# A change to a kernel

A Trainium2 kernel in raw Bass. Each change is traced through the code before it is run; then its result is given, and at the end why.

## The inputs

From the reference program:

~~~python
D_MODEL = 1024
BATCH = 1
SEQ = 256
DEPTH = 2
BLOCK = 128
HEAD_DIM = 64
N_HEADS_FOX = 16
N_HEADS_DIL = 16
WIDTH_FOX = N_HEADS_FOX * HEAD_DIM
WIDTH_DIL = N_HEADS_DIL * HEAD_DIM
DIL_PATTERNS = ((128, 1), (512, 4), (2048, 16))
N_HEADS_RET = 4
RET_QK_DIM = 256
RET_V_DIM = 512
RET_CHUNK = 128
ROT_BASE = 10000.0
EPS = 1e-6
NEG = -1e30
N_EVEN = (DEPTH + 1) // 2
N_ODD = DEPTH // 2
EVEN_IN = 4 * WIDTH_FOX + N_HEADS_FOX + 4 * WIDTH_DIL
EVEN_MIX = WIDTH_FOX + WIDTH_DIL
ODD_IN = 2 * N_HEADS_RET * RET_QK_DIM + 2 * N_HEADS_RET * RET_V_DIM
ODD_MIX = N_HEADS_RET * RET_V_DIM
f32 = jnp.float32
DEPTH_2 = 1
MIX_WIDTH = D_MODEL
SSM_WIDTH = MIX_WIDTH // 2
SSM_GROUP = 16
SSM_GROUPS = SSM_WIDTH // SSM_GROUP
SSM_STATE = 64
ATTN_WIDTH = MIX_WIDTH - SSM_WIDTH
N_Q_HEADS = ATTN_WIDTH // HEAD_DIM
N_KV_HEADS = 2
Q_PER_KV = N_Q_HEADS // N_KV_HEADS
KV_WIDTH = N_KV_HEADS * HEAD_DIM
IN_WIDTH = SSM_WIDTH + ATTN_WIDTH + 2 * KV_WIDTH
WINDOW = 128
NORM_EPS = 1e-6
def setup_inputs(seed=0):
    out = dict(first_inputs(seed))
    for name, value in second_inputs(seed + 1).items():
        if name != "x":
            out[name + "_2"] = value
    return out
def setup_inputs(seed=0):
    import zlib
    import numpy as np
    out = dict(_drawn_inputs(seed))
    spreads = {}
    factors = {'even_norm': 4.076,
     'ssm_lambda_re_2': 200.0,
     'b_glu_2': 5.949,
     'attn_sinks_2': 4.355,
     'odd_norm': 8.0,
     'ssm_lambda_im_2': 34.712,
     'ssm_log_dt_2': 36.872,
     'ssm_b_re_2': 47.72,
     'ssm_b_im_2': 48.4,
     'ssm_c_re_2': 48.368,
     'ssm_c_im_2': 48.184}
    for name, (base, spread) in spreads.items():
        noise = np.random.default_rng([zlib.crc32(name.encode()), seed]).standard_normal(out[name].shape)
        drawn = base * np.exp(spread * noise) if base else spread * noise
        out[name] = __import__('jax').numpy.asarray(drawn.astype(out[name].dtype))
    for name, factor in factors.items():
        out[name] = (out[name] * factor).astype(out[name].dtype)
    return out
~~~

## The kernel

This version passes the check below. Parts that the changes do not touch are left out, as marked.

~~~python
from contextlib import ExitStack
import numpy as np
import concourse.bass as bass
from concourse import mybir
F32 = mybir.dt.float32
F32R = mybir.dt.float32r
I32 = mybir.dt.int32
ACT = mybir.ActivationFunctionType
ALU = mybir.AluOpType
P = 128
S = 256
NB = S // P
D = 1024
KD = D // P
HD = 64
FOX_H = DIL_H = 16
# ... lines 17 to 19 left out
ST = SSM_G * SSM_N // P
# ... lines 21 to 23 left out
KF = DFF // P
ROPE_HALF = 8
EPS = 1e-6
# ... lines 27 to 39 stand in the diff
HALVED = 2
TOGETHER = (("ga", 0), ("ga", 1), ("gb", 0))
SUMS_AT = 10
# ... lines 43 to 49 left out
def constant_tables():
# ... lines 51 to 58 left out
    half = RET_QK // 2
# ... lines 60 to 68 left out
    return {
        "ident": f(np.eye(P)), "neg_bias": f(neg_bias), "rot": f(rot), "decay": f(decay),
# ... lines 71 to 102 left out
def build(nc, t):
# ... lines 104 to 109 left out
    with ExitStack() as ctx:
        sem = lambda name: ctx.enter_context(nc.semaphore(name))
        sb = lambda name, shape, dt=F32: ctx.enter_context(nc.sbuf_tensor(name, shape, dt))
        stage = sb("stage", [P, RING, UNIT])
        w_hi = sb("w_hi", [P, RING, UNIT], F32R)
        w_lo = sb("w_lo", [P, RING, UNIT], F32R)
        x = sb("x", [P, NB, D])
        act_t = sb("act_t", [P, 16, S], F32R)
        prob_slots = sb("prob_slots", [P, SLOTS, 384])
        prob, prob_t = prob_slots[:, 0:3, :], prob_slots[:, 3:5, :]
        big = sb("big", [P, 8192])
        forget_bias = big[:, 0:4096].rearrange("p (h k) -> p h k", h=FOX_H)
        forget_bias0 = big[:, 4096:6144].rearrange("p (h k) -> p h k", h=FOX_H)
# ... lines 123 to 126 left out
        mixed = sb("mixed", [P, NB, D])
# ... lines 128 to 133 left out
        c_both = sb("c_both", [P, 2, CT * P])
        c_pow[0] = c_both
        fade = c_both[:, :, :].rearrange("p c n -> p (c n)").rearrange("p (t n) -> p t n", t=ST)
        lag = sb("lag", [P, STEP, CT, P])
        row_a, row_b = sb("row_a", [P, D]), sb("row_b", [P, D])
        ident = sb("ident", [P, P])
        neg_bias = sb("neg_bias", [P, 3, S])
        rot = sb("rot", [P, 2, S])
        steps = sb("steps", [P, NC])
        inv_freq = sb("inv_freq", [P, ROPE_HALF])
        N_ROWS = 5 * KD + 3 * CT + 2 * ST
        col = sb("col", [P, N_ROWS])
# ... lines 146 to 150 left out
        sumsq, sumsq_b, rstd = sb("sumsq", [P, 18]), sb("sumsq_b", [P, 18]), sb("rstd", [P, 18])
        rstd_in, rstd_in_q = sb("rstd_in", [P, NB]), sb("rstd_in_q", [P, NB])
        rstd_mean = sumsq_b[:, 14:16]
        ones, diag = sb("ones", [P, P]), sb("diag", [P, NB, P])
# ... lines 155 to 162 stand in the diff
        cum_t = sb("cum_t", [FOX_H, S])
        N_HEADS = FOX_H + DIL_H + SINK_H
        neg_max, den, inv_den = sb("neg_max", [P, NB, N_HEADS]), sb("den", [P, NB, N_HEADS]), sb("inv_den", [P, NB, N_HEADS])
        sink, neg_sink, sink_exp = sb("sink", [P, SINK_H]), sb("neg_sink", [P, SINK_H]), sb("sink_exp", [P, NB, SINK_H])
        log_dt = sb("log_dt", [P, SSM_G])
        pos_i, pos = sb("pos_i", [P, NB], I32), sb("pos", [P, NB])
        NA = ST + NB * ROPE_HALF
        sm = {n: sb("sm_" + n, [P, NA]) for n in ("ang", "k", "r", "sin", "cos", "abs")}
        sp = {n: sb("sp_" + n, [P, ST]) for n in ("lre", "ldt", "dt", "mdt", "mag", "ar", "am", "ai", "fade", "den", "t", "fr", "fi", "hi", "lo")}
        stats, mean_var, ret_rstd = sb("stats", [P, NB, 6]), sb("mean_var", [P, RET_H, NB, 2]), sb("ret_rstd", [P, RET_H, NB])
        WORK = 12288
        free = -((nc.sbuf_base + 31) // 32 * 32) % P
        if free:
            sb("free", [P, free // 4])
        sb("work", [P, WORK])
        work_from = nc.sbuf_base - 4 * WORK
# ... lines 179 to 184 stand in the diff
        b_tmp = [over("b_tmp0", 10752, [P, ST, SSM_C]), over("b_tmp1", 11008, [P, ST, SSM_C])]
        pow_tmp_early = over("pow_tmp_early", 10240, [P, 2, 512])
        x_turned, x_square = over("x_turned", 0, [P, KD, S]), over("x_square", 2048, [P, KD // 2, 2, S])
        y_lo = over("y_lo", 0, [P, 16, S], F32R)
        q1, k1 = over("q1", 0, [P, RET_H, 2, S]), over("k1", 2048, [P, RET_H, 2, S])
        v1, gate1 = over("v1", 4096, [P, NB, 2048]), over("gate1", 8192, [P, NB, 2048])
        ret_hi = over("ret_hi", 4096, [P, 2, RET_H, 2, S], F32R)
        u_p = over("u_p", 0, [P, CT, STEP, NC])
        qkv = over("qkv", 1024, [P, NB, SINK_H + 3 * KV_H, HD])
        K_AT, V_AT = SINK_H, SINK_H + 2 * KV_H
        q_t, k_t = over("q_t", 3072, [P, 4, S]), over("k_t", 4096, [P, KV_H, S])
        inv_t, y_t, y_sq = over("inv_t", 3072, [P, 4, S]), over("y_t", 4608, [P, 4, S]), over("y_sq", 0, [P, 4, S])
        inv_wide = over("inv_wide", 0, [P, 2, NB, 4 * HD])
        gelu_hi, gelu_lo = over("gelu_hi", 5632, [P, CT, S], F32R), over("gelu_lo", 6656, [P, CT, S], F32R)
        ssm_a, ssm_b = over("ssm_a", 8192, [P, CT, 2, 4, NC]), over("ssm_b", 10240, [P, CT, 2, 4, NC])
        y_ssm = [ssm_b[:, ct, 0].rearrange("p q n -> p (q n)") for ct in range(CT)]
        ssm_out, gate_z = over("ssm_out", 1024, [P, NB, 512]), over("gate_z", 2048, [P, NB, 512])
        gained = over("gained", 8192, [P, NB, 512])
        rope_tmp = over("rope_tmp", 7168, [P, 768])
        ff_hi, ff_lo = over("ff_hi", 0, [P, KF, S], F32R), over("ff_lo", 5632, [P, KF, S], F32R)
# ... lines 205 to 207 left out
        ps = ctx.enter_context(nc.psum_tensor("ps", [P, 8 * BANK], F32))
        def bank(b, width=BANK, at=0):
            return ps[:, b * BANK + at:b * BANK + at + width]
# ... lines 211 to 213 left out
        hi_ready, lo_ready, lo_ready_pool, unit_used = sem("hi_ready"), sem("lo_ready"), sem("lo_ready_pool"), sem("unit_used")
# ... lines 215 to 236 left out
        scores, scored, exped, prob_turned, pv_done = (sem(n) for n in ("scores", "scored", "exped", "prob_turned", "pv_done"))
        prob_copied, prob_copied_act = sem("prob_copied"), sem("prob_copied_act")
# ... lines 239 to 251 left out
        def ffn_result(c, g):
            at = (4 * (c % 2) + 2 * g) * BANK
            return ps[:, at:at + 2 * BANK].rearrange("p (m v n) -> p m v n", m=2, v=2)
        def result(name, width=BANK):
            if name[0] == "down":
                at = (4 + 2 * name[1]) * BANK
                return ps[:, at:at + 2 * BANK].rearrange("p (b n) -> p b n", b=2)
            n = number[name]
            at = {("gb", 0): 4, ("gb", 1): 6}.get(name, n % 2 * 2) * BANK
            return ps[:, at:at + 2 * BANK].rearrange("p (b n) -> p b n", b=2)[:, :, 0:width]
        def ffn_turned_at(k):
            return (4, 2, 5, 3)[k] * BANK if k < 4 else 4 * BANK + k * S
# ... lines 264 to 266 left out
        def wide_parts(name, pair):
            at = WIDE[name][2 * pair] * BANK
            both = ps[:, at:at + 2 * BANK].rearrange("p (m v n) -> p m v n", m=2, v=2)
            return both[:, :, 0, :], both[:, :, 1, :]
# ... lines 271 to 282 left out
        def wait_lower(eng, u):
            if u in lower_by_pool:
                eng.wait_ge(lo_ready_pool, lower_by_pool.index(u) + 1)
            else:
                eng.wait_ge(lo_ready, sum(i not in lower_by_pool for i in range(u + 1)))
        def head_gates(i):
# ... lines 289 to 299 stand in the diff
        w_even = t["even_w_in"].rearrange("(t p) n -> p t n", p=P)
        even_at = {"qa": 0, "ka": 1024, "va": 2048, "ga": 3072, "fa": 4096, "qb": 4112, "kb": 5136, "vb": 6160, "gb": 7184}
        w_even_out = t["even_w_out"].rearrange("(t p) n -> p t n", p=P)
# ... lines 303 to 311 left out
        def unit_source(name, j):
            kind, c = name
            per = chunks[name][2]
            ks = slice(j * per, (j + 1) * per)
# ... lines 316 to 329 left out
        drive = ps[:, 4 * BANK:8 * BANK].rearrange("p (q t c n) -> p t c q n", q=4, t=CT, c=2)
        def y_of(ct, rows=slice(0, P)):
            return ps[rows, (6 + ct // 2) * BANK + (ct % 2) * S:(6 + ct // 2) * BANK + (ct % 2 + 1) * S].rearrange("p (j n) -> p j n", j=STEP)
        block = ctx.enter_context(nc.Block())
        @block.sync
        def _(sp_eng):
# ... lines 336 to 358 left out
            for b in range(NB):
                for c in range(2):
                    half = slice(c * 512, (c + 1) * 512)
# ... lines 362 to 365 left out
        def _(pool):
# ... lines 367 to 371 left out
            def root(i, width):
                c = slice(2 * i, 2 * i + 2)
# ... lines 374 to 388 left out
            pool.dma_start(wf_of, w_even[:, :, even_at["fa"]:even_at["fa"] + FOX_H]).then_inc(wf_in, 16)
# ... lines 390 to 394 left out
            def times_a(dst, src, tmp, conj):
                ar, ai = (sp[n][:].unsqueeze(2).to_broadcast([P, ST, 32]) for n in ("ar", "ai"))
                part = lambda v: v.rearrange("p (t n) -> p t n", t=ST)
# ... lines 398 to 418 left out
            def spread_sums(part):
                hs = slice(4 * part, 4 * part + 4)
                pool.dma_start(forget_bias[:, hs, :], t["cum_forget"][hs, :].partition_broadcast(P)).then_inc(cum_spread[part], 16)
            spread_sums(0)
            spread_sums(1)
            for part in range(4):
                hs = slice(4 * part, 4 * part + 4)
                pool.wait_ge(cum_spread[part], 16)
# ... lines 427 to 465 left out
            pool.wait_ge(scored, FOX_H)
# ... lines 467 to 540 left out
        def _(act):
            next_unit = [0]
            def hi_of_half(u, i):
                half = slice(i * UNIT // 2, (i + 1) * UNIT // 2)
                act.wait_ge(half_landed[u] if i == 0 else landed[u], 16)
                nc.scalar.activation(w_hi[:, u, half], stage[:, u, half], ACT.Copy).then_inc(hi_half_ready if i == 0 else hi_ready, 1)
            def split_hi(until):
                for u in range(next_unit[0], min(until, n_units)):
# ... lines 549 to 551 left out
                    nc.scalar.activation(w_hi[:, u % RING, :], stage[:, u % RING, :], ACT.Copy).then_inc(hi_ready, 1)
# ... lines 553 to 582 left out
            def hi_of_ret(h):
                for b in range(2):
                    act.wait_ge(turned, KD + 8 + 2 * h + b + 1)
                    nc.scalar.activation(ret_hi[:, b, h, :, :], bank(ODD_TURN_BANKS[2 * h + b]).rearrange("p (k n) -> p k n", k=2), ACT.Copy).then_inc(act_hi, 1)
            def hi_of_wide(parts):
                for i in parts:
                    act.wait_ge(heads_out, i + 1)
                    nc.scalar.activation(act_t[:, 2 * i:2 * i + 2, :], head_gates(i), ACT.Copy).then_inc(act_hi, 1)
            def copy_gates(i):
                act.wait_ge(turned, i + 1)
                nc.scalar.activation(head_gates(i), bank(GATE_TURN_BANKS[i]).rearrange("p (k n) -> p k n", k=2), ACT.Copy).then_inc(gate_copied, 1)
            act.dma_start(col[:], t["columns"]).then_inc(columns_in, 16)
            act.wait_ge(fills, 1)
            nc.scalar.activation(rstd_in_q[:], neg_half[:, 0:NB], ACT.Copy)
            act.wait_ge(columns_in, 16)
            def hi_of_x(k):
                act.wait_ge(x_turned_in[k // 2], 16)
                nc.scalar.activation(act_t[:, k, :], x_turned[:, k, :], ACT.Copy, scale=col[:, COL_EVEN + k:COL_EVEN + k + 1]).then_inc(act_hi, 1)
# ... lines 601 to 606 left out
            act.dma_start(ident[:], t["ident"]).then_inc(ident_in, 16)
# ... lines 608 to 633 left out
            for half, kind in enumerate(("ga", "gb")):
                for c in range(2):
# ... lines 636 to 641 left out
                    if (kind, c) == ("gb", 0):
                        act.wait_ge(wf_in, 16)
                        act.wait_ge(fills, 2)
                        nc.scalar.activation(wf_part(0), wf_of, ACT.Copy).then_inc(wf_hi_ready, 1)
            act.wait_ge(f_done, 1)
            nc.scalar.activation(gate_f[:, 2], ps[32:32 + FOX_H, 4 * BANK:4 * BANK + S], ACT.Copy).then_inc(f_low, 1)
# ... lines 648 to 652 left out
            def exponentials(n):
                act.wait_ge(scored, n + 1)
                e = prob_slots[:, n % SLOTS, :]
                nc.scalar.activation(e[:, 0:256], e[:, 0:256], ACT.Exp, bias=neg_max[:, 1, n:n + 1], scale=-1.0, accum_out=den[:, 1, n:n + 1])
# ... lines 657 to 664 stand in the diff
                for pair in range(2):
                    nc.scalar.activation(dst[pair], wide_parts(name, pair)[1], ACT.Copy).then_inc(lower_out, 1)
            heads_of_chunk = lambda dst, c: [dst[:, 4 * c + 2 * pair:4 * c + 2 * pair + 2, :] for pair in range(2)]
# ... lines 668 to 670 left out
            for half in range(2):
                v = "va" if half == 0 else "vb"
                if half == 1:
                    copy_gates(2)
                    copy_gates(3)
                    for part in range(2):
                        ahead((("qb", "kb")[part], 1))
                        act.wait_ge(b_turned, part + 1)
                        if part:
                            act.wait_ge(c_pow_ready, 1)
                        for i in range(4):
                            nc.scalar.activation(b_turn[:, 2 * part + i // 2, i % 2], bank(4 + i).rearrange("p (t n) -> p t n", t=CT), ACT.Copy).then_inc(b_ready, 1)
                for c in range(2):
# ... lines 684 to 695 left out
                        exponentials(16 * half + 2)
                        exponentials(16 * half + 3)
                    chunk_done(act, (v, c))
# ... lines 699 to 714 stand in the diff
            split_hi(chunks[("even_out", 0)][0] + 4)
            hi_of_wide(range(4, 8))
            out_and_turn("even_out", 1, KD + 8, COL_ODD)
# ... lines 718 to 724 left out
            for q in range(4):
                r = slice(32 * q, 32 * q + 32)
                nc.scalar.activation(lag[r, :, :, r].rearrange("p s t n -> p t s n"), ps[r, 4 * BANK:5 * BANK].rearrange("p (t s n) -> p t s n", t=CT, s=STEP),
                                     ACT.Copy).then_inc(lag_copied, 1)
            for c in range(4):
                ahead(("rv", c))
                chunk_done(act, ("rv", c))
                for b in range(NB):
                    ins = nc.scalar.activation(v1[:, b, c * 512:(c + 1) * 512], result(("rv", c))[:, b, :], ACT.Copy, scale=rstd[:, 2 + b:3 + b])
# ... lines 734 to 758 left out
            for b in range(NB):
                ins = nc.scalar.activation(qkv[:, b, 0:SINK_H, :], result(("sq", 0))[:, b, :].rearrange("p (h d) -> p h d", d=HD), ACT.Copy,
# ... lines 761 to 765 left out
            for b in range(NB):
                ins = nc.scalar.activation(qkv[:, b, K_AT:V_AT, :].rearrange("p (k r) d -> p k r d", r=2), kv[b][:, 0:KV_H, :].unsqueeze(2).to_broadcast([P, KV_H, 2, HD]),
                                           ACT.Copy, scale=rstd_in[:, b:b + 1])
            ins.then_inc(k_out, 1)
            for b in range(NB):
                ins = nc.scalar.activation(qkv[:, b, V_AT:V_AT + KV_H, :], kv[b][:, KV_H:2 * KV_H, :], ACT.Copy, scale=rstd_in[:, b:b + 1])
            ins.then_inc(drain_sem(("skv", 0)), 1)
            act.wait_ge(qk_turned, 1)
            nc.scalar.activation(q_t[:, 0:2, :].rearrange("p m n -> p (m n)"), bank(2), ACT.Copy)
            act.wait_ge(qk_turned, 2)
            nc.scalar.activation(q_t[:, 2:4, :].rearrange("p m n -> p (m n)"), bank(3), ACT.Copy)
            act.wait_ge(qk_turned, 3)
            nc.scalar.activation(k_t[:].rearrange("p m n -> p (m n)"), bank(1), ACT.Copy).then_inc(qk_ready, 1)
            def sink_terms(g):
                act.wait_ge(sink_sum, g + 1)
                part = sink_exp[:, :, 4 * g:4 * g + 4]
                nc.scalar.activation(part, part, ACT.Exp).then_inc(sink_exped, 1)
            def copy_inverse(g):
                act.wait_ge(inv_turned, g + 1)
                nc.scalar.activation(inv_t[:, 2 * g:2 * g + 2, :].rearrange("p k n -> p (k n)"), bank(g), ACT.Copy).then_inc(inv_copied, 1)
            def hi_of_heads(g):
# ... lines 787 to 800 stand in the diff
                hi_of_heads(g)
            for g in range(2):
                nc.scalar.activation(y_sq[:, 2 * g:2 * g + 2, :], y_t[:, 2 * g:2 * g + 2, :], ACT.Square).then_inc(y_squared, 1)
            def take_attn_half(c):
# ... lines 805 to 807 left out
                for b in range(NB):
                    ins = nc.scalar.activation(mixed[:, b, c * 512:(c + 1) * 512], result(("mix_attn", c))[:, b, :], ACT.Copy, scale=rstd[:, 8 + b:9 + b])
# ... lines 810 to 825 left out
            for c in range(2):
                for b in range(NB):
                    act.wait_ge(mixed_ready, 2 * c + b + 1)
                    half = slice(c * 512, (c + 1) * 512)
                    nc.scalar.activation(junk[:, b, half], mixed[:, b, half], ACT.Square, scale=D**-0.5, accum_out=(sumsq, sumsq_b)[c][:, 12 + b:13 + b]).then_inc(squared, 1)
            ahead(("mix_ssm", 1))
            for k in range(4):
                act.wait_ge(turned, 2 * KD + 20 + k + 1)
                src = ps[:, ffn_turned_at(k):ffn_turned_at(k) + S]
                nc.scalar.activation(act_t[:, k, :], src, ACT.Copy, scale=col[:, COL_FFN + k:COL_FFN + k + 1]).then_inc(act_hi, 1)
# ... lines 836 to 838 left out
            def ff_hi_of(c):
                act.wait_ge(ff_ready, c + 1)
                nc.scalar.activation(ff_hi[:, 2 * c:2 * c + 2, :], ff_val[:, c % 2, :].rearrange("p (k n) -> p k n", k=2), ACT.Copy).then_inc(ff_hi_ready, 1)
            for c in range(11):
                ahead(("ffn", c))
                for g in range(2):
                    act.wait_ge(unit_used, last_unit[("ffn", c)] + g)
                    nc.scalar.activation(ff_raw[:, c % 2, g, :].rearrange("p (m n) -> p m n", m=2), ffn_result(c, g)[:, :, 1, :], ACT.Copy).then_inc(ff_part, 1)
# ... lines 847 to 853 left out
            for b in range(NB):
                ins = nc.scalar.activation(down_out[:, b, 0:512], result(("down", 0))[:, b, :], ACT.Copy, scale=rstd[:, 14 + b:15 + b])
# ... lines 856 to 867 left out
        def _(dve):
            next_unit = [0]
            def lo_of_half(u, i):
                half = slice(i * UNIT // 2, (i + 1) * UNIT // 2)
# ... lines 872 to 917 left out
            nc.vector.memset(wf_both[:].bitcast(F32), 0.0).then_inc(fills, 1)
# ... lines 919 to 983 left out
            nc.vector.tensor_copy(sumsq[:, 0:2], bank(7, NB)).then_inc(squared, NB)
# ... lines 985 to 1002 left out
            TT(wf_part(32), wf_of, wf_part(0).bitcast(F32), ALU.subtract).then_inc(wf_lo_ready, 1)
# ... lines 1004 to 1010 left out
            for i, (f0, f1, op) in enumerate(((fr_b, fi_b, ALU.subtract), (fi_b, fr_b, ALU.add))):
                TT(b_tmp[0][:], b_in[0][:], f0, ALU.mult)
                then(TT(b_tmp[1][:], b_in[1][:], f1, ALU.mult))
                for a in range(2):
                    r = slice(a * SSM_N, (a + 1) * SSM_N)
# ... lines 1016 to 1022 left out
            then(TT(f_in, ps[0:FOX_H, 4 * BANK:4 * BANK + S], gate_f[:, 2], ALU.add))
            then(TT(f_in, f_in, rstd_row[0:FOX_H, :], ALU.mult))
# ... lines 1025 to 1030 left out
            nc.vector.tensor_tensor_scan(cum_t[:], ones[0:FOX_H, 0:1].to_broadcast([FOX_H, S]), f_in, 0.0, ALU.mult, ALU.add).then_inc(cum_ready, 1)
            def take_heads(name, dst, c):
                row = rstd_row_q if name[0] == "q" else rstd_row
                ahead((name, c))
                if (name, c) in WIDE:
                    out = [dst[:, 4 * c + 2 * pair:4 * c + 2 * pair + 2, :] for pair in range(2)]
                    for pair in range(2):
                        dve.wait_ge(lower_out, 2 * wide_names.index((name, c)) + pair + 1)
                        TT(out[pair], wide_parts((name, c), pair)[0], out[pair], ALU.add).then_inc(parts_added, 1)
                    for pair in range(2):
                        dve.wait_ge(parts_added, 2 * wide_names.index((name, c)) + pair + 1)
                        ins = TT(out[pair], out[pair], row[:].unsqueeze(1).to_broadcast([P, 2, S]), ALU.mult)
# ... lines 1043 to 1045 left out
                for pair in range(2):
                    ins = TT(dst[:, 4 * c + 2 * pair:4 * c + 2 * pair + 2, :], result((name, c))[:, pair, :].rearrange("p (m n) -> p m n", m=2),
# ... lines 1048 to 1051 left out
            def score_max(n, table):
                dve.wait_ge(scores, n + 1)
                if n >= SLOTS:
                    dve.wait_ge(pv_done, n - SLOTS + 1)
                src, dst = bank(n % 2), prob_slots[:, n % SLOTS, :]
# ... lines 1057 to 1062 left out
                    bias1, bias0 = neg_bias[:, table, :], neg_bias[:, table, P:S]
                if table == 2:
                    big = neg_sink[:, n - 32:n - 31]
# ... lines 1066 to 1073 stand in the diff
            def gate_heads(i):
                dve.wait_ge(pv_done, 4 * i + 4)
                dve.wait_ge(gate_copied, i + 1)
                o = bank(4 + i % 4).rearrange("p (k n) -> p k n", k=2)
                TT(head_gates(i), o, head_gates(i), ALU.mult).then_inc(heads_out, 1)
            for half in range(2):
# ... lines 1080 to 1089 left out
                for i in range(16 + 2):
# ... lines 1091 to 1093 left out
                    if i == 3 and half == 1:
                        lo_of_wide(range(1))
                    if i == 3:
# ... lines 1097 to 1105 stand in the diff
                    dve.wait_ge(c_in_landed, 16)
                    TS(c_both[:, 1, :], c_both[:, 1, :], -1.0, None, ALU.mult).then_inc(c_ready, 1)
                gate_heads(4 * half)
# ... lines 1109 to 1137 left out
            for kind, dst in (("rq", q1), ("rk", k1)):
                for c in range(2):
                    ahead((kind, c))
                    wide = (kind, c) in WIDE
                    for hh in range(2):
                        if wide:
                            both, count = dst[:, 2 * c + hh], 2 * wide_names.index((kind, c)) + hh + 1
                            dve.wait_ge(lower_out, count)
                            TT(both, wide_parts((kind, c), hh)[0], both, ALU.add).then_inc(parts_added, 1)
# ... lines 1147 to 1163 left out
            def ret_decay(h):
# ... lines 1165 to 1167 left out
                sc, d = bank(RET_SCORE_BANKS[h % 2]), prob_t[:, h % 2, :]
                TT(d[:, 0:256], sc[:, 0:256], decay[:, h, :], ALU.mult)
                TT(d[:, 256:384], sc[:, 256:384], decay[:, h, 0:P], ALU.mult).then_inc(ret_decayed, 1)
            def ret_center(h):
                dve.wait_ge(ret_pv, h + 1)
                for b in range(NB):
                    nc.vector.bn_stats(stats[:, b, :], bank(RET_OUT_BANKS[b])).then_inc(ret_stats, 1)
# ... lines 1175 to 1179 left out
                for b in range(NB):
                    ins = TS(v1[:, b, h * RET_V:(h + 1) * RET_V], bank(RET_OUT_BANKS[b]), mean_var[:, h, b, 0:1], None, ALU.subtract)
# ... lines 1182 to 1219 left out
            def ssm_drive(ct):
                src, w = drive[:, ct], slice(4 * ct, 4 * ct + 4)
# ... lines 1222 to 1227 left out
            def ssm_scan(ct):
                dve.wait_ge(v_ready, ct + 1)
                w = slice(4 * ct, 4 * ct + 4)
# ... lines 1231 to 1248 left out
            for pair in range(2):
                chunked = lambda v, m: v.rearrange("p (m n j) -> p m n j", m=m, j=STEP)
                ins = TT(u_p[:, 2 * pair:2 * pair + 2].rearrange("p m j n -> p m n j"), chunked(result(("u", 0))[:, pair, :], 2),
# ... lines 1252 to 1271 left out
            def sink_sums(g):
                dve.wait_ge(scored, 36 + 4 * g)
                h = slice(4 * g, 4 * g + 4)
                TT(sink_exp[:, :, h], neg_max[:, :, 32 + 4 * g:36 + 4 * g], sink[:, h].unsqueeze(1).to_broadcast([P, NB, 4]), ALU.add).then_inc(sink_sum, 1)
            def invert_sinks(g):
                dve.wait_ge(sink_exped, g + 1)
                dve.wait_ge(exped, 36 + 4 * g)
                n = slice(32 + 4 * g, 36 + 4 * g)
# ... lines 1280 to 1282 left out
            def scale_heads(g):
                dve.wait_ge(inv_copied, g + 1)
                dve.wait_ge(pv_done, 36 + 4 * g)
                TT(y_t[:, 2 * g:2 * g + 2, :], bank(4 + g).rearrange("p (k n) -> p k n", k=2), inv_t[:, 2 * g:2 * g + 2, :], ALU.mult).then_inc(y_t_ready, 1)
            def lo_of_heads(g):
                for k in range(2 * g, 2 * g + 2):
                    dve.wait_ge(act_hi, 3 * KD + 16 + k + 1)
                    STT(act_t[:, KD + k, :], y_t[:, k, :], col[:, COL_GATTN + k:COL_GATTN + k + 1], act_t[:, k, :].bitcast(F32), ALU.mult,
                        ALU.subtract).then_inc(act_lo, 1)
            for i in range(0, 8, 2):
                score_max(32 + i, 2)
                score_max(33 + i, 2)
                if i >= 2:
                    copy_prob(32 + i - 1)
                if i % 4 == 2:
                    sink_sums(i // 4)
                if i == 0:
# ... lines 1300 to 1306 stand in the diff
            lo_of_heads(1)
            split_lo(next_unit[0] + 1)
# ... lines 1309 to 1313 left out
            nc.vector.tensor_copy(sumsq[:, 8:10], bank(4, NB)).then_inc(squared, NB)
# ... lines 1315 to 1332 left out
            halves = (slice(0, 512), slice(512, 1024))
# ... lines 1334 to 1341 left out
            def mix_mean(b):
                dve.wait_ge(squared, squared_count(5) + 2 + b + 1)
                c = slice(12 + b, 13 + b)
                STT(sumsq[:, c], sumsq[:, c], EPS, sumsq_b[:, c], ALU.add, ALU.add).then_inc(block_mean, 1)
            def x_add(c, b, parts=1):
                dve.wait_ge(rstd_ready, 7 + b)
                for part in range(parts):
                    at = slice(part * (512 // parts), (part + 1) * (512 // parts))
                    to = slice(c * 512 + at.start, c * 512 + at.stop)
# ... lines 1351 to 1375 left out
            for k in range(4):
                dve.wait_ge(act_hi, 3 * KD + 24 + k + 1)
                src = ps[:, ffn_turned_at(k):ffn_turned_at(k) + S]
# ... lines 1379 to 1417 left out
        def _(pe):
# ... lines 1419 to 1490 left out
            def halved_unit(name, j, there):
                out, u = result(name), unit_no(name, j)
                tok = [slice(b * P, (b + 1) * P) for b in range(NB)]
                part = [slice(i * UNIT // 2, (i + 1) * UNIT // 2) for i in range(2)]
# ... lines 1495 to 1523 left out
            def wide_channels_unit(name, j, k_tiles, columns, there=always):
                hi, lo = unit_of(name, j)
                both = act_t[:, :, :].rearrange("p (v k) n -> p v k n", v=2)
                ks = range(2 * j, 2 * j + 2)
                for i, k in enumerate(ks):
                    there[0](k)
                    there[1](k)
                    for m in range(4):
                        mm(bank(WIDE[name][m]).rearrange("p (v n) -> p v n", v=2), columns(hi[:, i, :], m), both[:, :, k, :], start=(k == 0), stop=False,
                           skip_group_check=True)
                lower_there(name, j)
                for i, k in enumerate(ks):
                    for m in range(4):
                        ins = mm(bank(WIDE[name][m], S), columns(lo[:, i, :], m), act_t[:, k, :], start=False, stop=(k == k_tiles - 1), skip_group_check=True)
                ins.then_inc(unit_used, 1)
            def ffn_two_units(name, first, there=always, between=None):
                both = act_t[:, :, :].rearrange("p (v k) n -> p v k n", v=2)
                w = [slice(m * P, (m + 1) * P) for m in range(2)]
                ks = range(first * 2, first * 2 + 4)
                for j in range(first, first + 2):
                    hi, _ = unit_of(name, j)
                    for i, k in enumerate(ks):
                        there[1](k)
                        for m in range(2):
                            mm(ffn_result(name[1], j % 2)[:, m, :, :], hi[:, i, w[m]], both[:, :, k, :], start=(k == 0), stop=(k == KD - 1), skip_group_check=True)
# ... lines 1549 to 1573 left out
            def keep_busy(n, at=7):
                for _ in range(n):
                    mm(bank(at, P), ones[:], ones[:], start=True, stop=True)
            pe.wait_ge(fills, 1)
            keep_busy(WARM_BEFORE)
            for j in range(4):
                for name in TOGETHER:
                    if unit_no(name, j) == SUMS_AT:
                        pe.wait_ge(x_summed, 1)
                        for b in range(NB):
                            ins = mm(bank(7, 1, b), x_square[:, 0, 0, b * P:(b + 1) * P], ones[:, 0:1], start=True, stop=True)
# ... lines 1585 to 1597 left out
            for k in range(KD):
                w = wf_both[:, k * W_F:k * W_F + P]
                mm(bank(4, S), w, x_hi(k), start=(k == 0), stop=False)
                ins = mm(bank(4, S), w, x_lo(k), start=False, stop=(k == KD - 1))
# ... lines 1602 to 1608 left out
            def scores_of_pair(n, qs, ks):
                if n >= 2:
                    pe.wait_ge(scored, n)
                for at, width, tok in ((0, S, slice(P, S)), (2 * P, P, slice(0, P))):
                    even = mm(bank(0, width, at), qs[0][:, tok], ks[0][:, 0:width], start=True, stop=True)
# ... lines 1614 to 1633 stand in the diff
                if n % 8 == 4 and n // 8 % 2 == 1:
                    pe.wait_ge(gate_copied, i - 2)
                out = [bank(4 + i % 4, S, (n // 2) % 2 * S)[m * HD:(m + 1) * HD, :] for m in range(2)]
                e = [prob_slots[:, (n + m) % SLOTS, :] for m in range(2)]
                for m in range(2):
                    mm(out[m], v_of(n % 16 + m, 0), e[m][:, 0:S], start=True, stop=False, skip_group_check=True)
                for m in range(2):
                    mm(out[m][:, P:S], v_of(n % 16 + m, 1), e[m][:, S:S + P], start=False, stop=True, skip_group_check=True).then_inc(pv_done, 1)
# ... lines 1642 to 1649 stand in the diff
                        turn_gates(first // 4)
                    if i == 14:
                        turn_gates(first // 4 + 1)
                    if i == 16:
                        pe.wait_ge(gate_copied, first // 4 + 2)
# ... lines 1655 to 1663 stand in the diff
                for k in range(2 * g, 2 * g + 2):
                    for b in range(NB):
                        two = inv_wide[:, g, b, k % 2 * P:(k % 2 + 1) * P]
                        ins = nc.tensor.transpose(bank(g, P, k % 2 * S + b * P), two, ident[:])
                ins.then_inc(inv_turned, 1)
            def attend_sinks(q_of, k_of, v_of):
                for i in range(-2, 10, 2):
                    n = 32 + i
                    if i + 2 < 8:
                        scores_of_pair(n + 2, (q_of(i + 2), q_of(i + 3)), (k_of(i + 2), k_of(i + 3)))
# ... lines 1674 to 1679 left out
                        ssm_states(3)
                    if i >= 2:
                        values_of_two(n - 2, v_of)
# ... lines 1683 to 1690 stand in the diff
                        ssm_states(2)
            def values_and_attention(half, behind_last):
                rows_of = lambda i: slice((i % 2) * HD, (i % 2 + 1) * HD)
                q_of, k_of = lambda i: q0[rows_of(i), i // 2, :], lambda i: k0[rows_of(i), i // 2, :]
# ... lines 1695 to 1697 left out
                for j in range(4):
# ... lines 1699 to 1701 left out
                    if j >= 2:
                        i = 2 * j - 4
                        scores_of_pair(16 * half + i, (q_of(i), q_of(i + 1)), (k_of(i), k_of(i + 1)))
# ... lines 1705 to 1708 left out
                attend_gated(16 * half, q_of, k_of, lambda i, b: v0[:, b, i * HD:(i + 1) * HD], values_there, behind_last)
# ... lines 1710 to 1717 left out
            def turn_b(part):
                pe.wait_ge(heads_out, 4)
                pe.wait_ge(b_wide_ready, 2)
                pe.wait_ge(b_pow_ready, 2 * part + 1)
                if part:
                    pe.wait_ge(b_ready, 4)
                for i in range(4):
                    for ct in range(CT):
                        ins = nc.tensor.transpose(bank(4 + i, P, ct * P), b_pow[2 * part + i // 2][:, i % 2, ct * P:(ct + 1) * P], ident[:])
                ins.then_inc(b_turned, 1)
            for part, kind in enumerate(("qb", "kb")):
# ... lines 1729 to 1734 left out
                turn_b(part)
# ... lines 1736 to 1798 left out
            def ret_values_of(h):
# ... lines 1800 to 1807 left out
                mm(bank(hi_rows), e[:, 2 * P:3 * P], v1[:, 1, vv], start=False, stop=True).then_inc(ret_pv, 1)
# ... lines 1809 to 1969 left out
    for i, part in enumerate(parts):
# ... lines 1971 to 1994 left out
~~~

## The check

Each version is built for the chip and then run in the instruction-level simulator with its race detector on. The run must end, and the outputs must be finite and agree with the reference within bounds. A version can fail by a data race, a semaphore race, a deadlock, NaN or inf, wrong values, a read of memory that it has not written, or a refusal by the build. The simulator fills memory that was never written with NaN and refuses most reads of bytes that still belong to an earlier tile.

## Change 1, to the kernel above

~~~diff
--- before.py
+++ after.py
@@ -27,13 +27,13 @@
 NEG = 1e30
 BANK = 512
 RING = 4
-SLOTS = 6
+SLOTS = 8
 UNIT = 1024
 STEP = 4
 NC = S // STEP
 AHEAD = 3
 DOWN_LAST = 3
-COPIED_BY_ACT = (1, 3, 5, 7, 9, 13, 15)
+PAIRS_BY_ACT = (3, 5, 7)
 MASKS_AT, X_AT, TABLES_AT = 20, 46, 46
 FORGET_AT, PARAMS_AT = 5, 12
 WARM_BEFORE = 10
@@ -155,8 +155,7 @@
         rstd_row, rstd_row_q = sb("rstd_row", [P, S]), sb("rstd_row_q", [P, S])
         neg_half, half_pi = sb("neg_half", [P, 8]), sb("half_pi", [P, 1])
         W_F = P // 2
-        wf, wf_both = sb("wf", [P, KD * FOX_H]), sb("wf_both", [P, (KD + 1) * W_F], F32R)
-        wf_part = lambda at: wf_both[:, 0:KD * W_F].rearrange("p (k c) -> p k c", c=W_F)[:, :, at:at + FOX_H]
+        wf = sb("wf", [P, KD * FOX_H])
         wf_of = wf[:].rearrange("p (k h) -> p k h", k=KD)
         bf = sb("bf", [FOX_H, 1])
         gate_f = lag[0:FOX_H, 2:4, :, :].rearrange("p s t n -> p (s t n)").rearrange("p (s n) -> p s n", s=4)
@@ -179,6 +178,8 @@
         def over(name, at, shape, dt=F32):
             return nc.alloc_sbuf_tensor_at(name, shape, dt, offset=work_from + 4 * at)
         junk = over("junk", 10240, [P, NB, D])
+        wf_both = over("wf_both", 11264, [P, (KD + 1) * W_F], F32R)
+        wf_part = lambda at: wf_both[:, 0:KD * W_F].rearrange("p (k c) -> p k c", c=W_F)[:, :, at:at + FOX_H]
         q0, k0, v0 = over("q0", 0, [P, 8, S]), over("k0", 2048, [P, 8, S]), over("v0", 4096, [P, NB, 1024])
         gate0 = [over("gate_a", 6144, [P, NB, 1024]), over("gate_b", 8192, [P, NB, 1024])]
         b_in = [over("b_in_re", 10240, [P, ST, SSM_C]), over("b_in_im", 10496, [P, ST, SSM_C])]
@@ -289,11 +290,21 @@
             at = (i // 2) % 2 * 512 + i % 2 * 256
             return gate0[i // 4][:, :, at:at + 256]
         def turned_at(n):
-            return (6 if n < FOX_H + DIL_H and n % 16 < 2 else 2) + n % 2
+            return 6 if n < FOX_H + DIL_H and n % 16 < 2 else 2
+        def turned_half(n, m, h):
+            at = (turned_at(n) + h) * BANK + m * 192
+            return ps[:, at:at + 192].rearrange("p (a q) -> p a q", a=3)
+        def turned_pair(n):
+            both = ps[:, turned_at(n) * BANK:(turned_at(n) + 2) * BANK].rearrange("p (h c) -> p h c", h=2)
+            return both[:, :, 0:384].rearrange("p h (a q) -> p a h q", a=6)
+        def slots_of_pair(n):
+            two = prob_slots[:, n % SLOTS:n % SLOTS + 2, :].rearrange("p m c -> p (m c)")
+            return two.rearrange("p (a h q) -> p a h q", a=6, h=2)
         def copied_by_act(n):
-            return n % 2 == 0 if n >= FOX_H + DIL_H else n % 16 in COPIED_BY_ACT
+            pair = n // 2
+            return pair % 2 == 0 if n >= FOX_H + DIL_H else pair % 8 in PAIRS_BY_ACT
         def wait_copied(eng, n):
-            done = sum(copied_by_act(i) == copied_by_act(n) for i in range(n + 1))
+            done = sum(copied_by_act(i) == copied_by_act(n) for i in range(0, n + 1, 2))
             eng.wait_ge(prob_copied_act if copied_by_act(n) else prob_copied, done)
         def squared_count(i):
             return sum(2 * NB if n in SPLIT else NB for n in range(i + 1))
@@ -657,8 +668,8 @@
                 nc.scalar.activation(e[:, 256:384], e[:, 256:384], ACT.Exp, bias=neg_max[:, 0, n:n + 1], scale=-1.0,
                                      accum_out=den[:, 0, n:n + 1]).then_inc(exped, 1)
             def copy_prob_act(n):
-                act.wait_ge(prob_turned, n + 1)
-                nc.scalar.activation(prob_slots[:, n % SLOTS, :], bank(turned_at(n), 384), ACT.Copy).then_inc(prob_copied_act, 1)
+                act.wait_ge(prob_turned, n + 2)
+                nc.scalar.activation(slots_of_pair(n), turned_pair(n), ACT.Copy).then_inc(prob_copied_act, 1)
             def take_lower(name, dst):
                 ahead(name)
                 chunk_done(act, name)
@@ -699,16 +710,15 @@
                     for b in range(NB - c):
                         ins = nc.scalar.activation(v0[:, b, c * 512:(c + 1) * 512], result((v, c))[:, b, :], ACT.Copy, scale=rstd[:, b:b + 1])
                     ins.then_inc(drain_sem((v, c)), 1)
-                copy_prob_act(16 * half + 1)
                 split_hi(last_unit[(v, 1)] + 2 + AHEAD)
                 for n in range(16 * half + 4, 16 * half + 16):
-                    if copied_by_act(n - 2):
-                        copy_prob_act(n - 2)
+                    if n % 2 == 1 and copied_by_act(n - 3):
+                        copy_prob_act(n - 3)
                     exponentials(n)
                     if n % 16 == 11:
                         copy_gates(4 * half)
                 copy_gates(4 * half + 1)
-                copy_prob_act(16 * half + 15)
+                copy_prob_act(16 * half + 14)
             hi_of_wide(range(1, 4))
             copy_gates(6)
             copy_gates(7)
@@ -787,14 +797,13 @@
                 act.wait_ge(y_t_ready, g + 1)
                 for k in range(2 * g, 2 * g + 2):
                     nc.scalar.activation(act_t[:, k, :], y_t[:, k, :], ACT.Copy, scale=col[:, COL_GATTN + k:COL_GATTN + k + 1]).then_inc(act_hi, 1)
-            copied_behind = {33: 32, 37: 34, 38: 36}
+            copied_behind = {33: 32, 38: 36}
             for n in range(32, 40):
                 exponentials(n)
                 if n in copied_behind:
                     copy_prob_act(copied_behind[n])
                 if n in (37, 39):
                     sink_terms((n - 37) // 2)
-            copy_prob_act(38)
             for g in range(2):
                 copy_inverse(g)
             for g in range(2):
@@ -1066,8 +1075,8 @@
                 ttr(dst[:, 0:256], src[:, 0:256], bias1, 1.0, big, ALU.add, ALU.min, neg_max[:, 1, n:n + 1])
                 ttr(dst[:, 256:384], src[:, 256:384], bias0, 1.0, big, ALU.add, ALU.min, neg_max[:, 0, n:n + 1]).then_inc(scored, 1)
             def copy_prob(n):
-                dve.wait_ge(prob_turned, n + 1)
-                nc.vector.tensor_copy(prob_slots[:, n % SLOTS, :], bank(turned_at(n), 384)).then_inc(prob_copied, 1)
+                dve.wait_ge(prob_turned, n + 2)
+                nc.vector.tensor_copy(slots_of_pair(n), turned_pair(n)).then_inc(prob_copied, 1)
             def invert(g):
                 dve.wait_ge(exped, 8 * g + 8)
                 nc.vector.reciprocal(inv_den[:, :, 8 * g:8 * g + 8], den[:, :, 8 * g:8 * g + 8]).then_inc(inv_ready, 1)
@@ -1097,9 +1106,8 @@
                         chunk_done(dve, v)
                         TS(v0[:, 1, 512:1024], result(v)[:, 1, :], rstd[:, 1:2], None, ALU.mult).then_inc(v_block_ready, 1)
                     if i >= 3 and i % 2 == 1:
-                        for m in (n - 3, n - 2):
-                            if not copied_by_act(m):
-                                copy_prob(m)
+                        if not copied_by_act(n - 3):
+                            copy_prob(n - 3)
                     if i == 9 or i == 16:
                         invert(2 * half + i // 16)
                 if half == 0:
@@ -1300,7 +1308,7 @@
                     split_lo(next_unit[0] + 1)
             for g in range(2):
                 invert_sinks(g)
-            copy_prob(39)
+            copy_prob(38)
             scale_heads(0)
             lo_of_heads(0)
             scale_heads(1)
@@ -1614,20 +1622,22 @@
                     odd = mm(bank(1, width, at), qs[1][:, tok], ks[1][:, 0:width], start=True, stop=True)
                 even.then_inc(scores, 1)
                 odd.then_inc(scores, 1)
-            TURNED_PART_AT = (P, 2 * P, 0)
-            def turn_prob(n):
-                pe.wait_ge(exped, n + 1)
+            TURNED_PART_AT = (1, 2, 0)
+            def turn_pair(n):
                 if n >= 2 and turned_at(n) == turned_at(n - 2):
                     wait_copied(pe, n - 2)
                 if n == FOX_H:
                     pe.wait_ge(b_ready, 8)
-                for part in range(3):
-                    at = TURNED_PART_AT[part]
-                    ins = nc.tensor.transpose(bank(turned_at(n), P, at), prob_slots[:, n % SLOTS, part * P:(part + 1) * P], ident[:])
-                ins.then_inc(prob_turned, 1)
+                for m in range(2):
+                    pe.wait_ge(exped, n + m + 1)
+                    for part in range(3):
+                        for h in range(2):
+                            r = slice(h * P // 2, (h + 1) * P // 2)
+                            ins = nc.tensor.transpose(turned_half(n, m, h)[:, TURNED_PART_AT[part], :], prob_slots[r, (n + m) % SLOTS, part * P:(part + 1) * P], ident[r, r])
+                            if (m, part) == (1, 2):
+                                ins.then_inc(prob_turned, 1)
             def values_of_two(n, v_of):
-                for m in range(n, n + 2):
-                    wait_copied(pe, m)
+                wait_copied(pe, n)
                 i = n // 4
                 if n % 4 == 0 and 4 <= i < 8:
                     pe.wait_ge(heads_out, i - 3)
@@ -1642,8 +1652,10 @@
             def attend_gated(first, q_of, k_of, v_of, values_there, behind_last):
                 for i in range(0, 18, 2):
                     n = first + i
-                    if 0 < i and i + 2 < 16:
-                        scores_of_pair(n + 2, (q_of(i + 2), q_of(i + 3)), (k_of(i + 2), k_of(i + 3)))
+                    if i < 16:
+                        turn_pair(n)
+                    if i + 4 < 16:
+                        scores_of_pair(n + 4, (q_of(i + 4), q_of(i + 5)), (k_of(i + 4), k_of(i + 5)))
                     if i == 2:
                         values_there()
                     if i == 10:
@@ -1655,9 +1667,6 @@
                         behind_last()
                     if i >= 2:
                         values_of_two(n - 2, v_of)
-                    if i < 16:
-                        turn_prob(n)
-                        turn_prob(n + 1)
             def turn_inverse(g):
                 pe.wait_ge(inv_ready, 5 + g)
                 pe.wait_ge(scored, 39 + g)
@@ -1683,8 +1692,7 @@
                     if i == 2:
                         ssm_states(1)
                     if 0 <= i < 8:
-                        turn_prob(n)
-                        turn_prob(n + 1)
+                        turn_pair(n)
                     if i == 0:
                         ssm_states(0)
                     if i == 4:
~~~

### Trace

1. The hunks in order.
 - Constants: `SLOTS` goes 6 to 8, and `PAIRS_BY_ACT = (3, 5, 7)` replaces `COPIED_BY_ACT`.
 - `wf_both` leaves its own allocation and becomes `over("wf_both", 11264, [P, (KD + 1) * W_F], F32R)`.
 - `turned_at` yields bank 6 or 2 as a pair of banks; `turned_half`, `turned_pair`, `slots_of_pair` are new; `copied_by_act` and `wait_copied` count pairs.
 - `copy_prob_act` and `copy_prob` move a pair and wait `prob_turned >= n + 2`.
 - The ScalarE and VectorE call sites change.
 - `turn_pair` makes 64-row transposes; `attend_gated` turns first and scores two pairs ahead; `attend_sinks` calls `turn_pair`.

2. Space. `prob_slots` grows by 2 × 384 × 4 = 3072 bytes per partition. `wf_both` gave up 9 × 64 × 4 = 2304 bytes. Net growth is 768 bytes, less alignment by `free`. Other sizes are left out, so no total can be formed. Views `prob_slots[:, 0:3, :]` and `[:, 3:5, :]` stay inside eight slots.

3. `wf_both` at words 11264 to 11839 of work. Who else holds those words? `junk` is at 10240 with 2 × 1024 words, ending at 12288, so it covers them; `junk` block b = 1 is words 11264 to 12287. `b_tmp1` is 11008 + ST × SSM_C words; `b_tmp0` 10752 to 11008 puts one such buffer at 256 words, so it ends at 11264, exactly below. `b_in` fills 10240 to 10752. `pow_tmp_early` is 10240 + 1024 = 11264, also exactly below. `gate_b` ends at 10240. `ssm_b` starts at 10240 with CT × 2 × 4 × 64 words, and `gate1` covers 8192 to 12287; both are used after the even layer.

4. Does an early `junk` write meet `wf_both`? The fill is `nc.vector.memset(wf_both[:].bitcast(F32), 0.0).then_inc(fills, 1)`. The first even-layer sum of squares is formed from `x_square` at word 2048 by the matmul into `bank(7, 1, b)`, with `sumsq[:, 0:2]` copied out of bank 7, so that statistic needs no `junk`. The later printed `junk` write is for `mixed`, at the mix stage. The last `wf_both` reads are the matmuls into bank 4 before `f_done`; a `junk` write after `even_out` is ordered behind scores, hence behind those. The offset chosen abuts both neighbours, and `wf_both` is written, then read under the same name.

5. Does the memset precede the writers? ScalarE waits `act.wait_ge(fills, 2)` before `wf_part(0)`; VectorE writes `wf_part(32)` after. The columns used by the last matmul slice are k × 64 + 128 ≤ 576, inside the buffer. Closed.

6. Transposed layout. For `turned_half(n, m, h)` the address is `(turned_at + h) * 512 + m * 192`, with three 64-column pieces. The input is `prob_slots[r, ..., 128 columns]`, 64 rows, so the output is 128 partitions × 64 columns. Identity `ident[r, r]` is 64 × 64 on partitions starting at 0 or 64, the same as the operand. Row tiles are therefore (0) and (64).

7. Two row tiles into one bank? The Trainium skill's PSUM page says different row tiles may not access one bank at the same time. Here h = 0 writes bank 6 (or 2) and h = 1 writes bank 7 (or 3), always different banks. So the split by h keeps row tiles in separate banks. Other TensorE matmuls into those banks are separated by pair waits and semaphores checked below.

8. Copy shapes. `turned_pair` gives `p a h q` with sizes 128, 6, 2, 64 over 2 banks of 384 columns: strides 64, 512, 1. `slots_of_pair` gives 768 = 6 × 2 × 64 in order `a h q`. For a = 3m + part position, the slot column is m × 384 + a' × 128 + h × 64 + q. Query row h × 64 + q lands there. `TURNED_PART_AT = (1, 2, 0)` matches the former (P, 2P, 0). The pair is contiguous since n is even and SLOTS is 8: n % 8 + 2 ≤ 8. Four dimensions including partition fit. One read crosses two banks, which the skill's errata page allows on TRN2.

9. `prob_turned` counting. In `turn_pair`, (m, part) == (1, 2) is reached for h = 0 and 1, two increments per pair. After pair n the count is n + 2, which the copy waits for. MATMULs complete in order, so the earlier m = 0 results are in. Pair 0: count 2. Pair 38: count 40. Closed.

10. Is the slot overwritten while being read? `copy` writes slots only after both turns of the pair are complete, and both slots hold exped data. Correct.

11. Copy counts. Per half, pairs 3, 5, 7 go to ScalarE, pairs 0, 1, 2, 4, 6 to VectorE. ScalarE calls: n odd, n − 3 runs over 2, 4, …, 12 (n = 5 to 15), with pairs 3 (n − 3 = 6) and 5 (10); then `copy_prob_act(14)`. That is 3. VectorE: i odd from 3 to 17, n − 3 = 0, 2, …, 14, takes 0, 2, 4, 8, 12. Five. In the sinks, pairs 16 and 18 (n = 32, 36) are ScalarE, 34 and 38 VectorE. `copy_prob(32 + i - 1)` for i = 2, 4, 6 is printed unchanged with arguments 33, 35, 37.

12. Question: are those arguments still valid? The kernel prints `if i >= 2:` and `copy_prob(32 + i - 1)` without a guard, and the diff leaves it unchanged. For i = 2 it is `copy_prob(33)`, which now waits `prob_turned >= 35`. The count after pair 32 is 34; reaching 35 needs pair 34 turned, which needs `exped >= 36`, so `scored >= 36`. On VectorE, i = 2 does `score_max(34)` and `score_max(35)` before, so `scored` is 36 and pair 34 can be exped.

13. Is pair 34 turned without that copy? `turn_pair(34)` with `turned_at(34) == turned_at(32) == 2` waits for ScalarE copy 32, issued after n = 33. That needs `prob_turned >= 34`. So pair 34 turns and the wait for 35 passes. The effect of `copy_prob(33)`: `slots_of_pair(33)` takes slots 33 % 8 = 1 and 2, which are the second slot of pair 32 and the first of pair 34, while `turned_pair(33)` is banks 2 and 3 holding pair 34 data.

14. Correction to the reading of step 13: pair 34 belongs in slots 2 and 3. Data goes to slots 1 and 2 instead. Slot 1 is read by `values_of_two(32, ...)`, whose wait is only ScalarE's copy of 32, so is VectorE's write of slot 1 unordered with the TensorE read of that slot? It waits on the turn of 34, which `attend_sinks` issues after `values_of_two(n - 2)` for n = 34. At i = 2 values of pair 32 precede `turn_pair(34)` if the printed order holds: `if i >= 2: values_of_two(n - 2, v_of)` comes before `turn_pair(n)`. TensorE order then has slot 1 read before.

15. Next copies. i = 4: `copy_prob(35)` waits for 37, meaning pair 36 turned. But `turn_pair(36)` runs `wait_copied(pe, 34)`: `copied_by_act(34)` is pair 17, odd, so VectorE. The count is five per half, 10, plus pair 34, so `prob_copied >= 11`. `copy_prob(33)` supplies the eleventh. `values_of_two(34)` also passes, reading slots 2 and 3, where slot 2 holds the first head's transpose misplaced (slot 2 got head 35's), and slot 3 the untransposed one. Execution continues with wrong data.

16. Then `copy_prob(35)` supplies a twelfth, slots 3 and 4, with pair 36's banks. Those banks are also read by ScalarE's copy 36, which writes slots 4 and 5. Both wait only `prob_turned`, so slot 4 is written by two engines with nothing ordering them, and both read banks 2 and 3 at once. Likewise i = 6 gives `copy_prob(37)`, waiting 39, which needs pair 38, whose turn waits ScalarE's copy 36.

17. Does `copy_prob(37)` fit? 37 % 8 = 5, slots 5 and 6, fine. A slice overrun would need n % 8 = 7, not met here. So the build is not refused on shape. The neighbouring guard: are the arguments perhaps within a left-out `copied_by_act` test? The printed lines show none, and `copied_by_act(33)` has pair 16, true; there `32 + i - 1` is printed as is.18. Step 16 was wrong about the two engines: `exponentials(38)` needs `scored >= 39`, which VectorE raises after `copy_prob(35)` in its FIFO, so ScalarE's copy of 36 is later. The real gap is in the odd wait values. For pair 34 the increment to 35 comes from h = 0 of (1, 2), and the increment to 36 from h = 1. `copy_prob(33)` waits 33 + 2 = 35, so it may start while the h = 1 transpose is still writing bank 3, and its `turned_pair` reads banks 2 and 3. That is a TensorE write beside a VectorE read in one bank, with nothing ordering them.

19. The end repeats it. `values_of_two(38)` waits `prob_copied >= 12`, already met by `copy_prob(35)`. TensorE may then read slots 6 and 7 while `copy_prob(38)` writes them, held only by `prob_turned`.

20. Remaining places. In `attend_gated`, `scores_of_pair(n + 4)` waits `scored >= n + 4`, and the lookahead slots n + 4 and n + 5 need `pv_done >= n − 3`, met by pair n − 4. No cycle appears there. The callers of the first two score pairs are printed for j = 2 and 3 (i = 0 and 2).

21. Weighing: three stale calls with odd arguments are certain on every schedule. They first give an unordered PSUM access at `copy_prob(33)`, then unordered slot reads at pair 38. Pair 34 would also hold wrong values, but the race is met earlier. No wait is left unmet, so a hang is less likely. The forecast is a data race.

Verdict before the run: it fails with a data race (chance of passing: 4 in 100).

### Result

The version failed with a data race.

~~~text
PsumBankConflict: PSUM bank conflict (core 0): Activation READ(ps) and the earlier PE WRITE(ps) both use PSUM bank 2, partitions 0-31, and nothing orders them: the earlier instruction is PE instruction #599 and engine Activation is only synchronized with PE instructions through #582.
Prior Instruction I-4311 :  PE Matmult wait:S[exped]>=3 out=[dt.float32@ps_set+1088:[[4096, 128], [1, 64]]] in=[dt.float32@ident_set:[[128, 64], [1, 64]], dt.float32@prob_slots_set+768:[[3072, 64], [1, 128]]] start_tensor_calc=True stop_tensor_calc=True is_transpose=True tile_size=(64, 128) tile_position=(0, 0) 
Current Instruction I-1118 : ACT Activation wait:S[unit_used]>=40 out=[dt.float32@v0_53_set+512:[[2048, 128], [1, 512]]] in=[dt.float32@ps_set+1024:[[4096, 128], [1, 512]], 0, dt.float32@rstd_set:[[18, 128], [1, 1]], 0] func=ActivationFunctionType.Copy  update:S[chunk_drained_odd]++1
~~~

## Trying a fix

The PE line waits `exped` >= 3 and writes `ps_set+1088`, which is bank 2 plus 64, from `prob_slots_set+768`, slot 2: the first transpose of `turn_pair(2)`. The Activation line waits `unit_used` >= 40, reads bank 2 and writes `v0` at 512: block 0 of the second value chunk. Before the change `values_there()`, which likely waits for that chunk's drains, preceded the turn at i = 2. The moved `turn_pair(n)` now precedes it, and `exponentials(2)` releases the transpose before ScalarE's drain. The wait must come before the turn, in both halves; pair 0 can stay early in banks 6 and 7. Steps 12 to 19 found a second fault: `copy_prob(33)`, `(35)` and `(37)` are stale. VectorE owes pair 34 there, once, and pair 38 after the loop.

~~~diff
--- before.py
+++ after.py
@@ -1301,6 +1301,6 @@
                 score_max(32 + i, 2)
                 score_max(33 + i, 2)
-                if i >= 2:
-                    copy_prob(32 + i - 1)
+                if i == 4:
+                    copy_prob(34)
                 if i % 4 == 2:
                     sink_sums(i // 4)
@@ -1653,10 +1653,10 @@
                 for i in range(0, 18, 2):
                     n = first + i
+                    if i == 2:
+                        values_there()
                     if i < 16:
                         turn_pair(n)
                     if i + 4 < 16:
                         scores_of_pair(n + 4, (q_of(i + 4), q_of(i + 5)), (k_of(i + 4), k_of(i + 5)))
-                    if i == 2:
-                        values_there()
                     if i == 10:
                         turn_gates(first // 4)
~~~

Banks 2 and 3 are now written by `turn_pair` only behind `values_there()`. The drains of that chunk stand behind `exponentials(3)` and `score_max(3)`, which of the scores need only 0 to 3, and those are already issued at j = 2 and 3, so that wait closes no cycle through the scores. In the sinks `prob_copied` reaches 11 at pair 34 and 12 at pair 38, as `wait_copied` counts; pair 34 is turned before VectorE's copy at i = 4 needs it. The risk is left-out code: what `values_there` waits for, the gate banks, and users of `wf_both`'s new words. Chance of passing: 77 in 100.

The patched version passed the check.

The run confirms that the reordered trip and the single `copy_prob(34)` pass together; neither edit was tested alone, and no chip ran the patched version. The patch cures the bank fault. It gives up issuing pair 2's transposes, and with them scores 6 and 7 in banks 0 and 1, ahead of `values_there()`; those scores did not need the move. That the call waits for the drains remains a guess at left-out lines.

## Why change 1 failed

The deciding rule is in the message and in the Trainium skill's PSUM page: two engines must not touch one bank and quadrant at once. Before the change, `turn_prob(n)` came after `values_there()`. Bank 3 had the same opening towards VectorE's `TS(v0[:, 1, 512:1024], ...)`. A chip would be harmed: if they overlap, error 1004 and wrong reads; if the transposes run first, V is overwritten before its drain.

The trace in hindsight. The outcome was reached by a wrong cause, `copy_prob(33)`, in steps 12 to 18.

- Step 7, "separated by pair waits and semaphores checked below", is false: no later step checks the V result, and `exped >= 3` can be met before its drain.
- Step 21, "first give an unordered PSUM access at `copy_prob(33)`", is false: `turn_pair(2)` comes first.
- Step 10, "only after both turns of the pair are complete", holds for even arguments only, as step 18 shows.
- Step 15, "slot 2 holds the first head's transpose misplaced", is false and its own parenthesis contradicts it: slots 1 and 2 take heads 34 and 35.
- Step 16's missing order between the copies was corrected by step 18.

Step 20 looked at slots and left the turn moved ahead of `values_there()` untested. Its "need `pv_done >= n − 3`" is right for slot n + 4 only: `score_max(n + 5)` waits `pv_done >= n − 2`, which pair n − 4 also meets. The odd-argument copies are a real second fault by the code, which the failing run did not reach; the patched version lacks them. Step 3 inferred ST × SSM_C from offsets.

To carry over. When a PSUM writer is moved ahead of a call on the same engine, list which result still occupies its banks and where the reader's drain stands relative to the increment the writer waits on. An increment issued before the drain does not place that drain before the writer.
